# A change to a kernel

A Trainium2 kernel in raw Bass. Each change is traced through the code before it is run; then its result is given, and at the end why.

## The inputs

From the reference program:

~~~python
D_MODEL = 1024
BATCH = 1
SEQ = 1024
DEPTH = 1
DEC_BATCH = 8
DEC_SEQ = 1
PAST_LEN = 8192
PAGE_SIZE = 128
HEAD_DIM = 64
D_MIX = D_MODEL
SSD_HEADS = 8
SSD_D = SSD_HEADS * HEAD_DIM
SSD_GROUPS = 2
SSD_HEADS_PER_GROUP = SSD_HEADS // SSD_GROUPS
SSD_STATE = 128
SSD_CONV = 4
SSD_CONV_CH = SSD_D + 2 * SSD_GROUPS * SSD_STATE
SSD_CHUNK = 128
NSA_HEADS = 8
NSA_KV_HEADS = 2
NSA_GQA = NSA_HEADS // NSA_KV_HEADS
NSA_D = NSA_HEADS * HEAD_DIM
KV_D = NSA_KV_HEADS * HEAD_DIM
CMP_BLOCK = 64
CMP_HIDDEN = 128
SEL_BLOCK = 64
TOP_N = 16
WINDOW = 512
Q_BLOCK = 128
ROT_DIM = HEAD_DIM // 4
ROPE_THETA = 500000.0
N_EXPERTS = 64
TOP_K = 6
N_EXPERT_GROUPS = 8
TOPK_GROUPS = 4
D_EXPERT = 256
D_SHARED = 256
ROUTED_SCALE = 2.5
MOE_BLOCK = 128
DEEPNORM_ALPHA = (2.0 * DEPTH) ** 0.25
DEEPNORM_BETA = (8.0 * DEPTH) ** -0.25
LN_EPS = 1e-5
RMS_EPS = 1e-5
NEG = -1e30
FORCED_SCORE = 1e4
D_IN = sum(IN_SIZES)
kernel_name = 'hymba_ssd_nsa_moe_deepnorm_step'
~~~

The reference program's inputs, by name, type and shape:

~~~text
x_prompt: float32 [1, 1024, 1024]
x_sample: float32 [8, 1, 1024]
cache_kv_cmp: float32 [1, 640, 128, 2, 2, 64]
cache_kv_sel: float32 [1, 640, 128, 2, 2, 64]
page_table: int32 [8, 64]
cache_kv_win: float32 [1, 8, 512, 2, 2, 64]
state_ssm: float32 [1, 8, 8, 64, 128]
state_conv: float32 [1, 8, 3, 1024]
emb_ln_g: float32 [1024]
emb_ln_b: float32 [1024]
w_in: float32 [1, 1024, 2848]
conv_w: float32 [1, 4, 1024]
conv_b: float32 [1, 1024]
dt_bias: float32 [1, 8]
a_log: float32 [1, 8]
d_skip: float32 [1, 8]
ssd_norm_w: float32 [1, 512]
cmp_pe: float32 [1, 2, 64, 64]
cmp_w1: float32 [1, 2, 64, 64, 128]
cmp_b1: float32 [1, 2, 128]
cmp_w2: float32 [1, 2, 128, 64]
cmp_b2: float32 [1, 2, 64]
w_out: float32 [1, 1024, 1024]
ln1_g: float32 [1, 1024]
ln1_b: float32 [1, 1024]
router_w: float32 [1, 1024, 64]
router_bias: float32 [1, 64]
exp_w_gate: float32 [1, 64, 1024, 256]
exp_w_up: float32 [1, 64, 1024, 256]
exp_w_down: float32 [1, 64, 256, 1024]
sh_w_gate: float32 [1, 1024, 256]
sh_w_up: float32 [1, 1024, 256]
sh_w_down: float32 [1, 256, 1024]
ln2_g: float32 [1, 1024]
ln2_b: float32 [1, 1024]
~~~

## The kernel

This version passes the check below. Parts that the changes do not touch are left out, as marked.

~~~python
from contextlib import ExitStack
import numpy as np
import concourse.bass as bass
from concourse import mybir
F32 = mybir.dt.float32
I32 = mybir.dt.int32
U32 = mybir.dt.uint32
ALU = mybir.AluOpType
ACT = mybir.ActivationFunctionType
AX = mybir.AxisListType
P = 128
D = 1024
DC = D // P
SEQ = 1024
NT = SEQ // P
NS = 8
NTOK = SEQ + NS
# ... lines 18 to 20 left out
HD = 64
NH = 8
GQA = 4
RH = 8
KV = 256
# ... lines 26 to 28 left out
SCALE = HD ** -0.5
# ... lines 30 to 39 left out
    def sb(name, shape, dt=F32):
        t = ctx.enter_context(nc.sbuf_tensor(name, shape, dt))
        return t
    k.ident = sb("ident", [P, P])
    k.mask_le = sb("mask_le", [P, P])
    k.ones = sb("ones", [P, P])
    k.gd = sb("gd", [P, NT + 1, 32])
    return k
def project(nc, k, d):
    with ExitStack() as ctx:
        def sb(name, shape, dt=F32):
            return ctx.enter_context(nc.sbuf_tensor(name, shape, dt))
        def ps(name, shape):
            return ctx.enter_context(nc.psum_tensor(name, shape, F32))
        def sem(name):
            k.sems.append(ctx.enter_context(nc.semaphore(name)))
            return k.sems[-1]
# ... lines 57 to 68 left out
        pT = ps("pT", [P, 2, 512])
# ... lines 70 to 192 left out
        def _(g):
# ... lines 194 to 206 left out
        def _(pe):
            pe.sem_inc(hT_in_psum, 1)
            pe.sem_inc(heads_in_psum, 1)
            pe.wait_ge(consts, 16 * 9)
            def tile(t, R):
                pe.wait_ge(xn_ready, t + 1)
                pe.wait_ge(heads_out, t + 1)
                for c in range(DC):
                    last = nc.tensor.transpose(pT[:, c // 4, (c % 4) * P:(c % 4) * P + R],
                                               xn[0:R, c * P:(c + 1) * P], k.ident[0:R, 0:R])
                last.then_inc(hT_in_psum, 1)
# ... lines 218 to 249 left out
                nc.tensor.transpose(pKV[:, P:P + R], st[0:R, 1536:1664],
                                    k.ident[0:R, 0:R]).then_inc(heads_in_psum, 1)
# ... lines 252 to 258 left out
        def _(act):
            for free in (heads_out, qr_out, q_out, wg_out, xbc_out, z_out, conv_taken):
                act.sem_inc(free, 1)
            act.sem_inc(z_stored, 16)
# ... lines 263 to 265 left out
            def tile(t, R, xbc_dst, first=False):
                act.wait_ge(hT_in_psum, t + 2)
                for i in range(2):
                    last = nc.scalar.copy(hT[:, i * 4:i * 4 + 4, 0:R],
                                          pT[:, i, :].rearrange("p (c r) -> p c r", r=P)[:, :, 0:R])
                last.then_inc(hT_ready, 1)
                act.wait_ge(qr_out, t + 2)
                nc.scalar.copy(st[0:R, 0:512], pQ[0:R, :]).then_inc(q_out, 1)
# ... lines 274 to 276 left out
                nc.scalar.copy(xbc_dst, pX[:, :, :].rearrange("p b (c r) -> p (b c) r", r=P)[:, :, 0:R]
                               ).then_inc(xbc_out, 1)
# ... lines 279 to 285 stand in the diff
                act.wait_ge(z_stored, t * 16 + 16)
                nc.scalar.activation(zst[0:R, :], pZ[0:R, :], ACT.Silu).then_inc(z_out, 1)
            tile(0, P, k.xbcT[:, :, 3:3 + P], first=True)
# ... lines 289 to 292 left out
    def sb(name, shape, dt=F32):
        return ctx.enter_context(nc.sbuf_tensor(name, shape, dt))
    k.qT, k.qrT = sb("qT", [P, 4, NTOK]), sb("qrT", [P, 4, NTOK])
# ... lines 296 to 299 left out
    def sb(name, shape, dt=F32):
        return ctx.enter_context(nc.sbuf_tensor(name, shape, dt))
# ... lines 302 to 309 left out
def ssd(nc, k, d):
    with ExitStack() as ctx:
        def sb(name, shape, dt=F32):
            return ctx.enter_context(nc.sbuf_tensor(name, shape, dt))
        def ps(name, shape):
            return ctx.enter_context(nc.psum_tensor(name, shape, F32))
        def sem(name):
            k.sems.append(ctx.enter_context(nc.semaphore(name)))
            return k.sems[-1]
# ... lines 319 to 338 left out
        hx, ys = sb("hx", [P, 4, P]), sb("ys", [P, 4, NS])
# ... lines 340 to 342 left out
        pX, pB, pS, pY1, pY2 = (ps(n, [P, 512]) for n in ("ssd_pX", "ssd_pB", "ssd_pS", "ssd_pY1", "ssd_pY2"))
# ... lines 344 to 346 left out
        staged, in_psum, d_ready, exp_ready, m_ready = sem("staged"), sem("chunk_in_psum"), sem("d_ready"), sem("exp_ready"), sem("m_ready")
# ... lines 348 to 354 left out
        def _(sp):
# ... lines 356 to 373 left out
            sp.dma_start(zt[0:NS], d["z_silu"][SEQ:NTOK]).then_inc(z_loaded, 16)
# ... lines 375 to 396 left out
            def stage(c, u):
                nc.gpsimd.tensor_copy(prs_[u][:], pr[:, bass.ds(c, 1)].rearrange("p a k h -> p (a k) h"))
                nc.gpsimd.tensor_copy(cs_[u][:], cv[:, :, bass.ds(c * P, P)])
                g.drain().then_inc(staged, 1)
# ... lines 401 to 665 left out
GP = 32
# ... lines 667 to 671 left out
def compress(nc, k, d):
    with ExitStack() as ctx:
        def sb(name, shape, dt=F32):
            return ctx.enter_context(nc.sbuf_tensor(name, shape, dt))
        def ps(name, shape):
            return ctx.enter_context(nc.psum_tensor(name, shape, F32))
        def sem(name):
            k.sems.append(ctx.enter_context(nc.semaphore(name)))
            return k.sems[-1]
# ... lines 681 to 735 left out
            def step(b, h, x, n, last):
                sp.wait_ge(pages_used[x], n + 1)
                load_pages(sp, b, h, x, SP_PAGES, pages_loaded)
            groups(sp, step)
        @block.gpsimd
        def _(g):
            g.wait_ge(pt_loaded, 16)
            def step(b, h, x, n, last):
                g.wait_ge(pages_used[x], n + 1)
                load_pages(g, b, h, x, POOL_PAGES, pool_pages_loaded)
# ... lines 746 to 753 left out
        def _(pe):
# ... lines 755 to 765 left out
            def layer2(b):
                pe.wait_ge(kv_copied, b + 1)
                for h in range(2):
                    pe.wait_ge(hid_ready[h], b + 2)
                    at = h * GP * 2
# ... lines 771 to 777 left out
            def step(b, h, x, n, last):
                pe.wait_ge(pages_loaded[x], n * direct + direct + (PROMPT_DMAS if x == PX else 0))
                pe.wait_ge(pool_pages_loaded[x], n * pool + pool)
                pe.wait_ge(hid_ready[h], b + 1)
                layer1(x, h, lambda c, kv: cached[x][:, c, kv], 4 * GP)
                if h == 0 and not (isinstance(b, int) and b == 0):
                    layer2(b - 1)
# ... lines 785 to 787 left out
        def _(act):
            act.sem_inc(hid_ready[0], 1)
            for x in range(NB - 1):
                act.sem_inc(pages_used[x], 1)
# ... lines 792 to 804 left out
            def step(b, h, x, n, last):
                act.wait_ge(pages_used[x], n + 2)
                act.wait_ge(kv_in_psum, b + 1)
                silu(h, GP)
                with (act.If(last) if last is not None else ExitStack()):
                    load_pages(act, b + 1 + h, 1 - h, x, ACT_PAGES, pages_loaded)
            groups(act, step)
        @block.vector
        def _(v):
# ... lines 814 to 832 left out
def attend(nc, k, d):
    with ExitStack() as ctx:
        def sb(name, shape, dt=F32):
            return ctx.enter_context(nc.sbuf_tensor(name, shape, dt))
        def ps(name, shape):
            return ctx.enter_context(nc.psum_tensor(name, shape, F32))
        def sem(name):
            k.sems.append(ctx.enter_context(nc.semaphore(name)))
            return k.sems[-1]
        V = [sb(f"v_rows{br}", [P, NT, P]) for br in range(2)]
        K = [k.kselT, k.kwinT]
        diag, oldest = sb("mask_diag", [P, P]), sb("mask_oldest", [P, P])
# ... lines 845 to 851 stand in the diff
        nm, L, r = sb("neg_max", [P, 4]), sb("row_sum", [P, 4]), sb("gate_over_sum", [P, 4])
        Pc, PcT = sb("cmp_probs", [P, NT, P]), sb("cmp_probsT", [P, NT, P])
        mc, lc = sb("cmp_max", [P, NT, 8]), sb("cmp_sum", [P, NT, 8])
        pS = [ps(f"att_pS{u}", [P, 2, 512]) for u in range(2)]
        pT = ps("att_pT", [P, 2, 512])
        pO = [ps(f"att_pO{u}", [P, 512]) for u in range(2)]
# ... lines 858 to 868 stand in the diff
        NC_ = 8
        def branch(j):
            return j // 2, j % 2
        def first_key(t, br):
            return 0 if br == 0 else max(0, t - WIN_T) * P
        def keys(t, br):
            return (t + 1) * P - first_key(t, br)
        def pipeline(eng, t, stages):
            depth = len(stages) - 1
            def step(c, j, first):
                for i, stage in enumerate(stages):
                    if stage is None or (first and j - i < 0):
                        continue
                    stage(t, c if j - i >= 0 else c - 1, (j - i) % 4)
            for j in range(4):
                step(0, j, True)
            with eng.Fori(1, 4) as c:
                for j in range(4):
                    step(c, j, False)
            for j in range(depth):
                for i in range(j + 1, depth + 1):
                    if stages[i] is not None:
                        stages[i](t, 3, 4 + j - i)
        @block.sync
        def _(sp):
            for dst, src in ((diag, "mask_diag"), (oldest, "mask_neg"), (visn, "cmp_mask"), (vis, "cmp_vis"),
                             (spread, "spread16"), (slot, "slot_mask")):
# ... lines 896 to 900 left out
            sp.dma_start(d["x1"][NTOK:NTOK + P], zeros[:]).then_inc(filled, 16)
            sp.dma_start(d["acc"][NTOK:NTOK + P], zeros[:]).then_inc(filled, 16)
            for t in range(NT):
                sp.wait_ge(o_used, 16 * (t + 1) + 2)
                sp.dma_start(d["mix"][t * P:(t + 1) * P, 512:D], y[:, t]).then_inc(y_stored, 16)
            sp.wait_ge(y_stored, 16 * NT)
# ... lines 907 to 927 stand in the diff
                g.nop()
                nc.gpsimd.tensor_tensor(inv[:, j:j + 1], L[:, j:j + 1], minus_one[:], ALU.pow)
                g.drain()
# ... lines 931 to 967 stand in the diff
                pe.wait_ge(pt_copied, c * 4 + (t * 16 + j + 1))
                for i in range(keys(t, br) // P):
                    mm = nc.tensor.transpose(pT[:, i // 4, (i % 4) * P:(i % 4 + 1) * P], Pr[j % 2][:, i * P:(i + 1) * P],
                                             k.ident[:])
                mm.then_inc(t_done, 1)
            def values(t, c, j):
                br, gr = branch(j)
                k0, n = first_key(t, br) // P, keys(t, br) // P
                unit = c * 4 + (t * 16 + j)
                pe.wait_ge(pt_copied, unit + 2)
                pe.wait_ge(o_used, unit + 1)
                for i in range(n):
                    mm = nc.tensor.matmul(pO[j % 2][:, 0:P], PT[j % 2][:, i], V[br][:, k0 + i], start=(i == 0), stop=(i == n - 1))
                mm.then_inc(pv_done, 1)
# ... lines 982 to 992 left out
            for t in range(NT):
                if t >= 2:
# ... lines 995 to 1002 stand in the diff
            v.memset(kbd[:], 0.0)
# ... lines 1004 to 1012 left out
            def softmax_max(t, c, j):
# ... lines 1014 to 1020 stand in the diff
                v.drain()
                nc.vector.tensor_reduce(nm[:, j:j + 1], S[:, 0:n], AX.X, ALU.max, negate=True).then_inc(max_ready, 1)
            def add_out(t, c, j):
                br, gr = branch(j)
                unit = c * 4 + (t * 16 + j)
                v.wait_ge(pv_done, unit + 3)
                v.wait_ge(ratio_ready, unit + 1)
                ys = y[:, t, bass.ds(c * P + gr * HD, HD)]
                nc.vector.scalar_tensor_tensor(out=ys, in0=pO[j % 2][:, gr * HD:gr * HD + HD], scalar=r[:, j:j + 1], in1=ys,
                                               op0=ALU.mult, op1=ALU.add)
                v.drain().then_inc(o_used, 1)
            v.wait_ge(c_scores, 1)
            hs = Pc[:].rearrange("p t (h j) -> p t h j", j=16)
# ... lines 1034 to 1053 left out
            nc.vector.tensor_copy(PcT[:], pT[:].rearrange("p a (b q) -> p (a b) q", q=P))
            v.drain().then_inc(c_turned_sb, 1)
            for t in range(NT):
                v.wait_ge(c_out, t + 1)
                nc.vector.tensor_copy(y[:, t], pO[t % 2][:])
                v.drain().then_inc(y_start, 1)
            for t in range(NT):
                pipeline(v, t, (softmax_max, None, None, add_out))
        @block.scalar
        def _(act):
            act.sem_inc(pt_copied, 1)
            act.sem_inc(exp_free, 2)
            def exp(t, c, j):
                br, gr = branch(j)
                n = keys(t, br)
                act.wait_ge(max_ready, c * 4 + (t * 16 + j + 1))
                nc.scalar.activation(Pr[j % 2][:, 0:n], pS[j % 2][:].rearrange("p a b -> p (a b)")[:, 0:n], ACT.Exp,
                                     bias=nm[:, j:j + 1], accum_out=L[:, j:j + 1])
                act.drain().then_inc(exp_done, 1)
                act.sem_inc(exp_free, 1)
            def turned(t, c, j):
                br, gr = branch(j)
                unit = c * 4 + (t * 16 + j)
                n = keys(t, br) // P
                act.wait_ge(t_done, unit + 1)
                act.wait_ge(pv_done, unit + 1)
                nc.scalar.copy(PT[j % 2][:].rearrange("p a b -> p (a b)")[:, 0:n * P],
                               pT[:].rearrange("p a b -> p (a b)")[:, 0:n * P]).then_inc(pt_copied, 1)
            act.wait_ge(c_shift, 1)
            nc.scalar.activation(Pc[:], Pc[:], ACT.Exp, scale=SCALE).then_inc(c_exp, 1)
            for t in range(NT):
                pipeline(act, t, (exp, turned))
NJ = 16
QR = 32
PIECES = [None, (0, 0), (0, 1), (1, 0), (1, 1)]
def sample(nc, k, d):
    with ExitStack() as ctx:
        def sb(name, shape, dt=F32):
            return ctx.enter_context(nc.sbuf_tensor(name, shape, dt))
        def ps(name, shape):
            return ctx.enter_context(nc.psum_tensor(name, shape, F32))
        def sem(name):
            k.sems.append(ctx.enter_context(nc.semaphore(name)))
            return k.sems[-1]
# ... lines 1098 to 1108 left out
        W = QR + 1
        tile = [sb(f"kv_piece{u}", [P, W, 2, 2, HD]) for u in range(2)]
        prod = sb("prod", [P, 4 * W * HD])
        S, m, M = sb("piece_S", [P, 2, 4, W]), sb("piece_m", [P, 2, 4]), sb("piece_M", [P, 2, 4])
# ... lines 1113 to 1115 left out
        lj, Mj, wj = sb("l_joined", [32, 2, 2]), sb("M_joined", [32, 2, 2]), sb("w_joined", [32, 2, 2])
# ... lines 1117 to 1124 left out
        local_max, max_turned, max_joined, max_spread, p_ready, pv_done = (
            sem(n) for n in ("local_max", "max_turned", "max_joined", "max_spread", "p_ready", "pv_done"))
        last_head, prod_used = sem("last_head_multiplied"), sem("prod_used")
        idx_ready, shifted, expd, new_rows, stored, y_ready = (
            sem(n) for n in ("idx_ready", "shifted", "expd", "new_rows", "smp_stored", "y8_ready"))
# ... lines 1130 to 1132 left out
        def _(sp):
# ... lines 1134 to 1138 left out
            sp.dma_start(d["kv_win_sample"][:, 511, :], d["kv_win_all"][SEQ:NTOK]).then_inc(stored, 16)
# ... lines 1140 to 1152 left out
            sp.dma_start(d["mix"][SEQ:NTOK, 512:D], y.rearrange("p a b c -> p (a b c)")).then_inc(stored, 16)
            sp.wait_ge(stored, 48)
        @block.gpsimd
        def _(g):
            def gather(n):
                u = (n + 1) % 2
                if n:
                    g.wait_ge(pv_done, n)
                g.indirect_dma_start(tile[u][:, 0:QR].rearrange("p r a h e -> p (r a h e)"), None, d["cache_kv_sel"],
                                     bass.IndirectOffsetOnAxis(idx[:, n:n + 1], 0)).then_inc(gathered[u], 16)
# ... lines 1163 to 1181 left out
        def _(pe):
# ... lines 1183 to 1192 left out
            nc.tensor.transpose(pC[0:64, 0:P], sA[:], k.ident[:]).then_inc(pe_, 1)
# ... lines 1194 to 1197 left out
            nc.tensor.transpose(pC[:, 2 * P:2 * P + 64], sP[:], k.ident[0:64, 0:64]).then_inc(pe_, 1)
# ... lines 1199 to 1203 left out
            for b in range(NS):
                for gr in range(2):
                    at = b * 8 + gr * 4
# ... lines 1207 to 1212 left out
            for n, sel in enumerate(PIECES):
                hs, u, rows = (2, 0, QR + 1) if sel is None else (1, n % 2, QR)
                pe.wait_ge(local_max, n + 1)
                nc.tensor.transpose(pM[0:4 * hs, 0:P], m[:, 0:hs].rearrange("p h c -> p (h c)"), k.ident[:]).then_inc(max_turned, 1)
                pe.wait_ge(max_joined, n + 1)
                nc.tensor.transpose(pM[:, P:P + 4 * hs], mtx[0:4 * hs].rearrange("p a b -> p (a b)"),
                                    k.ident[0:4 * hs, 0:4 * hs]).then_inc(max_spread, 1)
# ... lines 1220 to 1228 left out
                mm.then_inc(pv_done, 1)
            pe.wait_ge(dve, 6)
            for c in range(4):
                for gr in range(2):
                    at = (c * 2 + gr) * HD
# ... lines 1234 to 1237 left out
        def _(act):
            act.wait_ge(shifted, 1)
            nc.scalar.activation(sP[:], sP[:], ACT.Exp, scale=SCALE, accum_out=st1[:, 1:2])
            act.drain().then_inc(expd, 1)
# ... lines 1242 to 1250 stand in the diff
            v.wait_ge(pe_, 1)
# ... lines 1252 to 1269 left out
            v.wait_ge(expd, 1)
# ... lines 1271 to 1314 left out
            def piece(n, u, heads, rows):
                hs = len(heads)
# ... lines 1317 to 1365 left out
            v.wait_ge(pv_done, len(PIECES))
# ... lines 1367 to 1376 left out
            v.wait_ge(expd, len(PIECES) + 2)
# ... lines 1378 to 1404 left out
NE, TOPK, NGRP, KGRP = 64, 6, 8, 4
NBLK = (NTOK * TOPK + NE * (P - 1)) // P + 1
MIN_BLK = NTOK * TOPK // P
FE = 256
def alloc_routing(nc, ctx, k):
    def sb(name, shape, dt=F32):
        return ctx.enter_context(nc.sbuf_tensor(name, shape, dt))
    k.toks = sb("slot_token", [P, P], I32)
    k.slot_w = sb("slot_weight", [P, NBLK])
    k.plan = sb("block_plan", [1, P], I32)
def route(nc, k, d):
    with ExitStack() as ctx:
        def sb(name, shape, dt=F32):
            return ctx.enter_context(nc.sbuf_tensor(name, shape, dt))
        def ps(name, shape):
            return ctx.enter_context(nc.psum_tensor(name, shape, F32))
        def sem(name):
            k.sems.append(ctx.enter_context(nc.semaphore(name)))
            return k.sems[-1]
# ... lines 1424 to 1428 left out
        acc = sb("acc_tile", [P, D])
        mT, xT = sb("mixT", [P, DC, P]), sb("x1T", [P, DC, P])
        hs, eg, hT = sb("sh_h", [P, FE]), sb("sh_e", [P, FE]), sb("sh_hT", [P, 2, P])
        stats, mv, rstd = sb("stats1", [P, 2, 6]), sb("mv1", [P, 2]), sb("rstd1", [P, 2])
        mhalf, eps = sb("mhalf1", [P, 1]), sb("eps1", [P, 1])
        sc_, bi = sb("scores", [P, NE]), sb("biased", [P, NE])
# ... lines 1435 to 1438 left out
        oh, ohw = sb("choice_oh", [P, TOPK, NE]), sb("choice_prod", [P, TOPK, NE])
        ws = sb("w_sum", [P, 2])
# ... lines 1441 to 1455 stand in the diff
        pR, pH = pRH[:, 0:P], pRH[:, P:3 * P]
        consts, mix_loaded, xr_loaded, mix_in_psum, mixT_ready, proj_done, in_used = (
            sem(n) for n in ("r_consts", "mix_loaded", "xr_loaded", "mix_in_psum", "mixT_ready", "proj_done", "in_used"))
        stats_ready, rstd_ready, x1_ready, x1_in_psum, x1T_ready, router_done, gu_done = (
# ... lines 1460 to 1470 stand in the diff
            step(-1, -1, 1, P, P, None)
            with eng.Fori(0, NT // 2 - 1) as i:
                for u in range(2):
                    step(i * 2 + u, i, u, P, P, P)
            step(NT - 2, NT // 2 - 1, 0, NS, P, P)
            step(NT - 1, NT // 2 - 1, 1, None, NS, P)
            step(NT, NT // 2, 0, None, None, NS)
        @block.sync
        def _(sp):
            def step(t, i, u, Rm, Rx, Rh):
                if Rm:
                    sp.wait_ge(mix_in_psum, t + 3)
                    sp.dma_start(mx[0:Rm], d["mix"][bass.ds(t * P + 2 * P, Rm)]).then_inc(mix_loaded, 16)
                    sp.wait_ge(in_used, t + 3)
                    sp.dma_start(xr[0:Rm], d["xres"][bass.ds(t * P + 2 * P, Rm)]).then_inc(xr_loaded, 16)
                if Rx:
                    sp.wait_ge(x1_ready, t + 2)
                    sp.dma_start(d["x1"][bass.ds(t * P + P, Rx)], xs[1 - u][0:Rx]).then_inc(x1_stored[1 - u], 16)
                if Rh:
                    sp.wait_ge(acc_ready, t + 2)
                    sp.dma_start(d["acc"][bass.ds(t * P, Rh)], acc[0:Rh]).then_inc(acc_stored, 16)
            step(-2, -1, 0, P, None, None)
            for dst_, src in ((gain, bcast(d["ln1_g"], [P, D])), (bias, bcast(d["ln1_b"], [P, D])),
# ... lines 1494 to 1496 left out
                              (sd, d["sh_down"].rearrange("(c p) n -> p c n", p=P)), (io64, d["iota"][:, 0:NE]), (io128, d["iota"]),
# ... lines 1498 to 1503 stand in the diff
        @block.gpsimd
        def _(g):
# ... lines 1506 to 1512 left out
                nc.gpsimd.tensor_tensor(rstd[0:R, 1:2], rstd[0:R, 0:1], mhalf[0:R, :], ALU.pow).then_inc(rstd_ready, 1)
# ... lines 1514 to 1519 stand in the diff
            pe.wait_ge(k.w_out_loaded, 16)
            def turn(src, R, done):
                for c in range(DC):
                    mm = nc.tensor.transpose(pT[:, c // 4, (c % 4) * P:(c % 4) * P + R], src[0:R, c * P:(c + 1) * P],
                                             k.ident[0:R, 0:R])
                mm.then_inc(done, 1)
            def step(t, i, u, Rm, Rx, Rh):
# ... lines 1527 to 1565 left out
            pe.wait_ge(dv, 1)
            m2 = mask[:].rearrange("p t e -> p (t e)")
            for i, (a, b) in enumerate(((0, 512), (512, (NT + 1) * NE))):
                nc.tensor.matmul(pT[:, i, 0:b - a], lt[:], m2[:, a:b], start=True, stop=True)
                mm = nc.tensor.matmul(pO[:, i, 0:b - a], k.ones[:], m2[:, a:b], start=True, stop=True)
# ... lines 1571 to 1583 stand in the diff
                for n in range(2):
                    nc.scalar.copy(dst[:, n * 4:n * 4 + 4, 0:R], pT[:, n, :].rearrange("p (c r) -> p c r", r=P)[:, :, 0:R])
                act.drain().then_inc(done, 1)
            def step(t, i, u, Rm, Rx, Rh):
                if Rm:
                    act.wait_ge(mix_in_psum, t + 4)
                    turned(mT, Rm, mixT_ready)
                if Rh:
                    act.wait_ge(h_in_psum, t + 1)
                    nc.scalar.copy(hT[:, :, 0:Rh], pH.rearrange("p (c r) -> p c r", r=P)[:, :, 0:Rh]).then_inc(hT_ready, 1)
                if Rx:
                    act.wait_ge(x1_in_psum, t + 2)
                    turned(xT, Rx, x1T_ready)
                    act.wait_ge(gu_done, t + 2)
                    nc.scalar.activation(eg[0:Rx], pG[0:Rx, 0:FE], ACT.Exp, scale=-1.0).then_inc(exp_ready, 1)
                    act.wait_ge(router_done, t + 2)
                    act.wait_ge(r_free, t + 2)
                    nc.scalar.activation(sc_[0:Rx], pR[0:Rx, 0:NE], ACT.Exp, scale=-1.0).then_inc(scores_ready, 1)
            pipeline(act, step)
        @block.vector
        def _(v):
            v.sem_inc(in_used, 1)
            v.sem_inc(acc_ready, 1)
            v.sem_inc(r_free, 1)
            v.sem_inc(x1_stored[0], 16)
            v.sem_inc(x1_stored[1], 16)
# ... lines 1610 to 1619 stand in the diff
            def norm(t, half, xs, stored, R):
                v.wait_ge(proj_done, t + 1)
# ... lines 1622 to 1648 left out
            def choose(t, R):
# ... lines 1650 to 1687 left out
                nc.vector.tensor_tensor(oh[0:R], i3, e3(ef[0:R, bass.ds(t, 1)].rearrange("p a c -> p c a"), [R, TOPK, NE]),
                                        ALU.is_equal)
                v.drain()
                nc.vector.tensor_reduce(mask[0:R, bass.ds(t, 1)].rearrange("p a e -> p (a e)"),
# ... lines 1692 to 1698 stand in the diff
                v.drain()
# ... lines 1700 to 1709 left out
            def step(t, i, u, Rm, Rx, Rh):
                if Rh:
                    add_shared(t, xs[u], Rh)
                if Rm:
                    norm(t + 2, i + 1, xs[u], x1_stored[u], Rm)
                if Rx:
                    hidden(t + 1, Rx)
                    choose(t + 1, Rx)
            pipeline(v, step)
            v.drain().then_inc(dv, 1)
            v.wait_ge(pp, 1)
# ... lines 1721 to 1748 left out
            v.drain().then_inc(dv, 1)
            nc.vector.tensor_tensor(dst[:], dst[:], e3(nbl[:].rearrange("p (a e) -> p a e", a=1), [P, NT + 1, NE]), ALU.add)
            v.drain()
            for t in range(NT + 1):
                nc.vector.tensor_tensor(oh[:], e3(io64[:].rearrange("p (a e) -> p a e", a=1), [P, TOPK, NE]),
                                        e3(ef[:, t].rearrange("p (c a) -> p c a", a=1), [P, TOPK, NE]), ALU.is_equal)
                v.drain()
                nc.vector.tensor_tensor(oh[:], oh[:], e3(dst[:, t].rearrange("p (a e) -> p a e", a=1), [P, TOPK, NE]), ALU.mult)
# ... lines 1757 to 1779 stand in the diff
            nc.vector.tensor_scalar(half_counts[:, 0:NBLK // 2], io64[0:1, 0:NBLK // 2], 2.0, incl[0:1, NE - 1:NE], ALU.mult, ALU.is_lt)
            v.drain()
            nc.vector.tensor_reduce(ws[0:1, 0:1], half_counts[:, 0:NBLK // 2], AX.X, ALU.add)
            v.drain()
# ... lines 1784 to 1797 stand in the diff
            return ctx.enter_context(nc.sbuf_tensor(name, shape, dt))
        def ps(name, shape):
            return ctx.enter_context(nc.psum_tensor(name, shape, F32))
        def sem(name):
            k.sems.append(ctx.enter_context(nc.semaphore(name)))
            return k.sems[-1]
# ... lines 1804 to 1809 left out
        pT = ps("e_pT", [P, 2, 512])
        pG, pY = two(ps, "e_pG", [P, 512]), two(ps, "e_pY", [P, 2, 512])
# ... lines 1812 to 1821 left out
        def _(sp):
# ... lines 1823 to 1839 left out
        def _(g):
# ... lines 1841 to 1846 left out
            def add(n, u, first=False):
                if not first:
                    g.wait_ge(y_added, n * 16)
                    g.sem_inc(ysb_free, 1)
# ... lines 1851 to 1877 left out
        def _(pe):
            pe.sem_inc(x_turned, 2)
            pe.sem_inc(gu_done, 2)
            pe.sem_inc(down_done, 2)
            nb = number_of_blocks(pe)
            def turn(n, i, u):
                pe.wait_ge(gathered[u], i * 16 + 16)
                x8 = xg[u][:].rearrange("s (p c) -> s c p", c=DC)
                for c in range(DC):
                    mm = nc.tensor.transpose(pT[:, c // 4, (c % 4) * P:(c % 4 + 1) * P], x8[:, c], k.ident[:])
                mm.then_inc(x_turned, 1)
# ... lines 1889 to 1961 left out
def finish(nc, k, d):
    with ExitStack() as ctx:
        def sb(name, shape, dt=F32):
            return ctx.enter_context(nc.sbuf_tensor(name, shape, dt))
        def sem(name):
            k.sems.append(ctx.enter_context(nc.semaphore(name)))
            return k.sems[-1]
        gain, bias = sb("ln2_g_sb", [P, D]), sb("ln2_b_sb", [P, D])
        acc, out = sb("f_acc", [P, NT + 1, D]), sb("f_out", [P, NT + 1, D])
# ... lines 1971 to 1976 left out
        rows = [P] * NT + [NS]
# ... lines 1978 to 2009 left out
        def _(act):
# ... lines 2011 to 2015 left out
        def _(v):
# ... lines 2017 to 2088 left out
FORMS = {
    "y_prompt": (SEQ, D), "y_sample": (NS, D), "kv_cmp_prompt": (SEQ, KV), "kv_sel_prompt": (SEQ, KV),
    "kv_win_prompt": (512, KV), "ssm_prompt": (NH * HD, P), "conv_prompt": (3, D), "kv_cmp_sample": (NS, KV),
    "kv_sel_sample": (NS, KV), "kv_win_sample": (NS, 512, KV), "ssm_sample": (NS, NH * HD, P),
    "conv_sample": (NS, 3, D),
# ... lines 2094 to 2100 stand in the diff
    inv = (500000.0 ** (-np.arange(RH, dtype=np.float32) / RH)).astype(np.float32)
    pos = np.concatenate([np.arange(SEQ), np.full(P, PAST)]).astype(np.float32)
    ang = pos[:, None] * inv[None]
# ... lines 2104 to 2112 left out
def laid_out(a):
    cols = np.cumsum([0, 512, 1024, 8, 512, 128, 128, 128, 128, 128, 128, 24])
    z, xbc, dt, q, kc, vc, ks, vs, kw, vw, g = (np.arange(cols[n], cols[n + 1]) for n in range(11))
    pair = np.array([g_ * GQA + c for c in range(GQA) for g_ in range(2)])
# ... lines 2117 to 2145 left out
        for step in steps[6:]:
# ... lines 2147 to 2167 left out
~~~

## The check

Each version is built for the chip and then run in the instruction-level simulator with its race detector on. The run must end, and the outputs must be finite and agree with the reference within bounds. A version can fail by a data race, a semaphore race, a deadlock, NaN or inf, wrong values, a read of memory that it has not written, or a refusal by the build. The simulator fills memory that was never written with NaN and refuses most reads of bytes that still belong to an earlier tile.

## Change 1, to the kernel above

~~~diff
--- before.py
+++ after.py
@@ -279,7 +279,7 @@
                 act.wait_ge(heads_in_psum, t + 2)
                 at = bass.ds(t * P, R)
                 nc.scalar.copy(k.qT[:, :, at], pT[:, 0, :].rearrange("p (c r) -> p c r", r=P)[:, :, 0:R])
-                nc.scalar.copy(k.qrT[:, :, at], pT[:, 1, :].rearrange("p (c r) -> p c r", r=P)[:, :, 0:R])
+                nc.scalar.activation(k.qrT[:, :, at], pT[:, 1, :].rearrange("p (c r) -> p c r", r=P)[:, :, 0:R], ACT.Copy, scale=SCALE)
                 nc.scalar.copy(k.kselT[:, at], pKV[:, 0:R])
                 nc.scalar.copy(k.kwinT[:, at], pKV[:, P:P + R]).then_inc(heads_out, 1)
                 act.wait_ge(z_done, t + 1)
@@ -845,7 +845,6 @@
         visn, vis = sb("cmp_mask", [P, NT, 16]), sb("cmp_vis", [P, NT, 16])
         spread, slot = sb("spread16", [16, P]), sb("slot_mask", [P, 8])
         kbd, vbd = sb("kc_blockdiag", [P, 32]), sb("vc_blockdiag", [P, 512])
-        qst = [sb(f"q_staged{g}", [P, P]) for g in range(2)]
         Pr = [sb(f"probs{u}", [P, SEQ]) for u in range(2)]
         PT = [sb(f"probsT{u}", [P, NT, P]) for u in range(2)]
         y = sb("nsa_y", [P, NT, 512])
@@ -858,11 +857,11 @@
         consts = sem("att_consts")
         c_scores, c_shift, c_exp, c_probs, c_turned, c_turned_sb, c_out, y_start = (
             sem(n) for n in ("c_scores", "c_shift", "c_exp", "c_probs", "c_turned", "c_turned_sb", "c_out", "y_start"))
-        staged, s_done, max_ready, exp_done, t_done, pt_copied, pv_done, o_used = (
-            sem(n) for n in ("q_is_staged", "s_done", "max_ready", "exp_done", "t_done", "pt_copied", "pv_done", "o_used"))
+        s_done, max_ready, exp_done, t_done, pt_copied, pv_done, o_used = (
+            sem(n) for n in ("s_done", "max_ready", "exp_done", "t_done", "pt_copied", "pv_done", "o_used"))
         y_stored, y_free = sem("nsa_y_stored"), sem("vbd_ready")
         exp_free, ratio_ready = sem("exp_free"), sem("ratio_ready")
-        scale, minus_one, inv = sb("q_scale", [P, P]), sb("minus_one", [P, 1]), sb("inv_sum", [P, 4])
+        minus_one, inv = sb("minus_one", [P, 1]), sb("inv_sum", [P, 4])
         zeros_ready, filled = sem("zeros_ready"), sem("slots_filled")
         zeros = sb("zero_rows", [P, D])
         block = ctx.enter_context(nc.Block())
@@ -907,21 +906,9 @@
             sp.wait_ge(filled, 32)
         @block.gpsimd
         def _(g):
-            g.memset(qst[0][:], 0.0)
-            g.memset(qst[1][:], 0.0)
             g.memset(zeros[:], 0.0)
-            g.memset(scale[:], SCALE)
             g.memset(minus_one[:], -1.0)
             g.drain().then_inc(zeros_ready, 1)
-            def stage(t, c):
-                g.wait_ge(s_done, c * 4 + (t * 16 + 4))
-                g.nop()
-                for gr in range(2):
-                    rows = slice(gr * 64, gr * 64 + 64)
-                    nc.gpsimd.tensor_tensor(qst[gr][rows, :],
-                                            k.qrT[rows, bass.ds(c, 1), t * P:(t + 1) * P].rearrange("p a n -> p (a n)"),
-                                            scale[rows, :], ALU.mult)
-                g.drain().then_inc(staged, 1)
             def ratio(t, c, j):
                 br, gr = branch(j)
                 g.wait_ge(exp_done, c * 4 + (t * 16 + j + 1))
@@ -931,37 +918,34 @@
                 nc.gpsimd.tensor_tensor(r[:, j:j + 1], k.gd[:, t, bass.ds(c * 2 + ((br + 1) * 8 + gr), 1)], inv[:, j:j + 1],
                                         ALU.mult)
                 g.drain().then_inc(ratio_ready, 1)
-            def pair(t, c, before):
-                stage(t, c)
-                if before is not None:
-                    ratio(*before, 3)
+            for t in range(NT):
+                if t:
+                    ratio(t - 1, 3, 3)
                 for j in range(3):
-                    ratio(t, c, j)
-            for t in range(NT):
-                pair(t, 0, (t - 1, 3) if t else None)
+                    ratio(t, 0, j)
                 with g.Fori(1, 4) as c:
-                    pair(t, c, (t, c - 1))
+                    ratio(t, c - 1, 3)
+                    for j in range(3):
+                        ratio(t, c, j)
             ratio(NT - 1, 3, 3)
         @block.tensor
         def _(pe):
-            pe.sem_inc(s_done, 4)
             pe.sem_inc(pv_done, 2)
             pe.wait_ge(consts, 16 * NC_)
             nc.tensor.matmul(pT[:, 0, 0:P], spread[:], k.vc_p[:].rearrange("p h e -> p (h e)"), start=True,
                              stop=True).then_inc(c_turned, 1)
             def scores(t, c, j):
-                br, gr = branch(j)
+                br, _ = branch(j)
                 k0, n = first_key(t, br), keys(t, br)
+                pe.wait_ge(exp_free, c * 4 + (t * 16 + j + 2))
                 for i in range(0, n, 512):
                     w = min(512, n - i)
-                    mm = nc.tensor.matmul(pS[j % 2][:, i // 512, 0:w], qst[gr][:], K[br][:, k0 + i:k0 + i + w],
-                                          start=True, stop=True)
-                mm.then_inc(s_done, 1)
-            def scores_staged(t, c, j):
-                if j == 0:
-                    pe.wait_ge(staged, c + (t * 4 + 1))
-                pe.wait_ge(exp_free, c * 4 + (t * 16 + j + 1))
-                scores(t, c, j)
+                    for gr in range(2):
+                        rows = slice(gr * 64, gr * 64 + 64)
+                        mm = nc.tensor.matmul(pS[gr][:, i // 512, 0:w],
+                                              k.qrT[rows, c, t * P:(t + 1) * P], K[br][rows, k0 + i:k0 + i + w], start=True, stop=True)
+                        if i + w == n:
+                            mm.then_inc(s_done, 1)
             def turn(t, c, j):
                 br, gr = branch(j)
                 pe.wait_ge(exp_done, c * 4 + (t * 16 + j + 1))
@@ -995,8 +979,17 @@
                     pe.wait_ge(y_start, t - 1)
                 nc.tensor.matmul(pO[t % 2][:], PcT[:, t], vbd[:], start=True, stop=True).then_inc(c_out, 1)
             pe.wait_ge(y_start, NT)
-            for t in range(NT):
-                pipeline(pe, t, (scores_staged, turn, values))
+            units = [(t, c, j) for t in range(NT) for c in range(4) for j in range(4)]
+            for n, (t, c, j) in enumerate(units):
+                if j % 2 == 0:
+                    scores(t, c, j)
+                if n >= 1:
+                    turn(*units[n - 1])
+                if n >= 2:
+                    values(*units[n - 2])
+            turn(*units[-1])
+            values(*units[-2])
+            values(*units[-1])
         @block.vector
         def _(v):
             v.sem_inc(o_used, 2)
@@ -1014,7 +1007,7 @@
                 br, gr = branch(j)
                 n = keys(t, br)
                 S = pS[j % 2][:].rearrange("p a b -> p (a b)")
-                v.wait_ge(s_done, c * 4 + (t * 16 + j + 5))
+                v.wait_ge(s_done, c * 4 + (t * 16 + j + 1))
                 nc.vector.tensor_tensor(S[:, n - P:n], S[:, n - P:n], diag[:], ALU.add)
                 if br == 1 and t >= WIN_T:
                     nc.vector.tensor_tensor(S[:, 0:P], S[:, 0:P], oldest[:], ALU.add)
@@ -1242,9 +1235,9 @@
             for n, sel in enumerate(PIECES):
                 act.wait_ge(shifted, n + 2)
                 hs, rows = (2, QR + 1) if sel is None else (1, QR)
-                nc.scalar.activation(S[:, 0:hs, :, 0:rows], S[:, 0:hs, :, 0:rows], ACT.Exp, scale=SCALE).then_inc(expd, 1)
+                nc.scalar.activation(S[:, 0:hs, :, 0:rows], S[:, 0:hs, :, 0:rows], ACT.Exp).then_inc(expd, 1)
             act.wait_ge(shifted, len(PIECES) + 2)
-            nc.scalar.activation(wj[:], wj[:], ACT.Exp, scale=SCALE).then_inc(expd, 1)
+            nc.scalar.activation(wj[:], wj[:], ACT.Exp).then_inc(expd, 1)
         @block.vector
         def _(v):
             v.wait_ge(consts, 16 * (NC_ - 1))
@@ -1441,15 +1434,13 @@
         mask, pre, dst = sb("chosen", [P, NT + 1, NE]), sb("tokens_before", [P, NT + 1, NE]), sb("dest_all", [P, NT + 1, NE])
         cmp_, nbl, incl = sb("cnt_cmp", [P, NE, 16]), sb("n_blocks_e", [P, NE]), sb("blocks_incl", [P, NE])
         dstf = sb("dest_f", [P, NT + 1, TOPK])
-        chosen_w = sb("choice_weight", [P, NT + 1, TOPK])
-        blkf, slotf = sb("dest_block", [P, NT + 1, TOPK]), sb("dest_in_block", [P, NT + 1, TOPK])
+        dest = sb("dest_slot", [P, NT + 1, TOPK], I32)
+        choice = sb("token_and_weight", [P, NT + 1, TOPK, 2])
         tokf = sb("tok_f", [P, NT + 1])
-        in_block = [sb(f"block_oh{u}", [P, TOPK, 2, NBLK]) for u in range(2)]
-        at_slot = [sb(f"slot_oh{u}", [P, TOPK, P]) for u in range(2)]
-        vacant = sb("vacant", [P, NBLK])
         ip, ble, be = sb("iota_p", [P, 1]), sb("blk_cmp", [P, NE]), sb("blk_expert", [P, 1])
         half_counts = sb("half_counts", [1, NE])
         io128 = sb("slot_in_block", [P, P])
+        empty, slots = sb("empty_slots", [NBLK, P, 2]), sb("slot_rows", [NBLK, P, 2])
         pT = ps("r_pT", [P, 2, 512])
         pO, pD = ps("r_pO", [P, 2, 512]), ps("r_pD", [P, 2, 512])
         pRH, pG = ps("r_pRH", [P, 512]), ps("r_pG", [P, 512])
@@ -1460,11 +1451,11 @@
             sem(n) for n in ("r_stats", "r_rstd", "x1_ready", "x1_in_psum", "x1T_ready", "router_done", "gu_done"))
         exp_ready, h_ready, h_in_psum, hT_ready, down_done, acc_ready, acc_stored, r_free = (
             sem(n) for n in ("r_exp", "sh_h_ready", "sh_h_in_psum", "sh_hT_ready", "sh_down_done", "acc_ready", "acc_stored", "router_read"))
-        dv, pp, choices_ready, placed = (sem(n) for n in ("d_steps", "p_steps", "choice_onehots", "placed"))
+        dv, pp, zero_stored, dest_ready, scattered, slots_loaded = (
+            sem(n) for n in ("d_steps", "p_steps", "zero_stored", "dest_ready", "scattered", "slots_loaded"))
         scores_ready = sem("scores_ready")
         x1_stored = [sem(f"x1_stored{u}") for u in range(2)]
         block = ctx.enter_context(nc.Block())
-        rows_of = [P] * NT + [NS]
         def pipeline(eng, step, begun=False):
             if not begun:
                 step(-2, -1, 0, P, None, None)
@@ -1498,6 +1489,13 @@
                               (lt, d["mask_lt"]), (thr, d["block_starts"]), (tokf, d["token_ids"]), (ip, d["iota_p"])):
                 sp.dma_start(dst_[:] if not isinstance(dst_, bass.AP) else dst_, src).then_inc(consts, 16)
             pipeline(sp, step, begun=True)
+            sp.wait_ge(dv, 1)
+            sp.dma_start(d["slot_rows"].rearrange("(n s) a -> n (s a)", s=P), empty[:].rearrange("n s a -> n (s a)")
+                         ).then_inc(zero_stored, 16)
+            sp.wait_ge(scattered, 16 * TOPK * (NT + 1))
+            sp.wait_ge(zero_stored, 16)
+            sp.dma_start(slots[:].rearrange("n s a -> n (s a)"), d["slot_rows"].rearrange("(n s) a -> n (s a)", s=P)
+                         ).then_inc(slots_loaded, 16)
             sp.wait_ge(x1_stored[0], 16 * (NT // 2 + 2))
             sp.wait_ge(x1_stored[1], 16 * (NT // 2 + 1))
             sp.wait_ge(acc_stored, 16 * (NT + 2))
@@ -1514,6 +1512,13 @@
             with g.Fori(0, NT) as t:
                 inv_std(t, P)
             inv_std(NT, NS)
+            g.wait_ge(zero_stored, 16)
+            for t in range(NT + 1):
+                g.wait_ge(dest_ready, t + 1)
+                R = P if t < NT else NS
+                for c in range(TOPK):
+                    g.indirect_dma_start(d["slot_rows"], bass.IndirectOffsetOnAxis(dest[0:R, t, c:c + 1], 0),
+                                         choice[0:R, t, c], None).then_inc(scattered, 16)
         @block.tensor
         def _(pe):
             pe.sem_inc(mix_in_psum, 1)
@@ -1571,13 +1576,10 @@
             mm.then_inc(pp, 1)
             pe.wait_ge(dv, 2)
             nc.tensor.transpose(pR[0:1], be[:], k.ident[:]).then_inc(pp, 1)
-            for t, R in enumerate(rows_of):
-                pe.wait_ge(choices_ready, t + 1)
-                for c in range(TOPK):
-                    mm = nc.tensor.matmul(pG[:, 0:2 * NBLK], at_slot[t % 2][0:R, c],
-                                          in_block[t % 2][0:R, c].rearrange("p a n -> p (a n)"),
-                                          start=(t == 0 and c == 0), stop=(t == NT and c == TOPK - 1))
-                mm.then_inc(placed, 1)
+            pe.wait_ge(slots_loaded, 16)
+            for a in range(2):
+                mm = nc.tensor.transpose(pG[:, a * P:a * P + NBLK], slots[:, :, a], k.ident[0:NBLK, 0:NBLK])
+            mm.then_inc(pp, 1)
         @block.scalar
         def _(act):
             def turned(dst, R, done):
@@ -1610,10 +1612,13 @@
             v.sem_inc(acc_stored, 16)
             v.memset(mask[:], 0.0)
             v.memset(ef[:], 0.0)
-            v.memset(chosen_w[:], 0.0)
+            v.memset(choice[:], 0.0)
+            v.memset(empty[:], 0.0)
             v.wait_ge(consts, 16 * 13)
             v.drain()
-            nc.vector.tensor_scalar(tokf[:], tokf[:], 1.0, None, ALU.add)
+            nc.vector.tensor_scalar(empty[:, :, 0], io128[0:NBLK], float(NTOK), None, ALU.add)
+            for c in range(TOPK):
+                nc.vector.tensor_copy(choice[:, :, c, 0], tokf[:])
             v.drain()
             def e3(ap, shape):
                 return bcast(ap, shape)
@@ -1692,7 +1697,7 @@
                                         oh[0:R].rearrange("p c e -> p e c"), AX.X, ALU.add)
                 nc.vector.tensor_tensor(ohw[0:R], oh[0:R], e3(sc_[0:R].rearrange("p (a e) -> p a e", a=1), [R, TOPK, NE]), ALU.mult)
                 v.drain().then_inc(r_free, 1)
-                wt = chosen_w[0:R, bass.ds(t, 1)].rearrange("p a c -> p (a c)")
+                wt = choice[0:R, bass.ds(t, 1), :, 1].rearrange("p a c -> p (a c)")
                 nc.vector.tensor_reduce(wt, ohw[0:R], AX.X, ALU.add)
                 v.drain()
                 nc.vector.tensor_reduce(ws[0:R, 0:1], wt, AX.X, ALU.add)
@@ -1757,23 +1762,7 @@
                 v.drain()
                 nc.vector.tensor_reduce(dstf[:, t], oh[:], AX.X, ALU.add)
                 v.drain()
-            nc.vector.tensor_scalar(blkf[:], dstf[:], 1.0 / P, (P - 1) / (2.0 * P), ALU.mult, ALU.subtract)
-            v.drain()
-            nc.vector.tensor_scalar(blkf[:], blkf[:], 12582912.0, None, ALU.add)
-            v.drain()
-            nc.vector.tensor_scalar(blkf[:], blkf[:], 12582912.0, None, ALU.subtract)
-            v.drain()
-            nc.vector.scalar_tensor_tensor(out=slotf[:], in0=blkf[:], scalar=-float(P), in1=dstf[:], op0=ALU.mult, op1=ALU.add)
-            v.drain()
-            for t, R in enumerate(rows_of):
-                if t >= 2:
-                    v.wait_ge(placed, t - 1)
-                for c in range(TOPK):
-                    nc.vector.tensor_scalar(at_slot[t % 2][0:R, c], io128[0:R], slotf[0:R, t, c:c + 1], None, ALU.is_equal)
-                    for a, value in enumerate((tokf[0:R, t:t + 1], chosen_w[0:R, t, c:c + 1])):
-                        last = nc.vector.tensor_scalar(in_block[t % 2][0:R, c, a], io128[0:R, 0:NBLK], blkf[0:R, t, c:c + 1],
-                                                       value, ALU.is_equal, ALU.mult)
-                last.then_inc(choices_ready, 1)
+                nc.vector.tensor_copy(dest[:, t], dstf[:, t]).then_inc(dest_ready, 1)
             v.wait_ge(pp, 2)
             nc.vector.tensor_copy(k.plan[:, 0:NBLK], pR[0:1, 0:NBLK])
             nc.vector.tensor_copy(k.plan[:, P - 1:P], incl[0:1, NE - 1:NE])
@@ -1784,14 +1773,9 @@
             nc.vector.tensor_tensor(ws[0:1, 1:2], incl[0:1, NE - 1:NE], ws[0:1, 0:1], ALU.subtract)
             v.drain()
             nc.vector.tensor_copy(k.plan[:, P - 3:P - 1], ws[0:1, 0:2])
-            v.wait_ge(placed, NT + 1)
-            nc.vector.tensor_copy(k.slot_w[:], pG[:, NBLK:2 * NBLK])
-            nc.vector.tensor_scalar(vacant[:], pG[:, 0:NBLK], 0.0, None, ALU.is_equal)
-            nc.vector.tensor_scalar(ip[:], ip[:], float(NTOK + 1), None, ALU.add)
-            v.drain()
-            nc.vector.tensor_scalar(vacant[:], vacant[:], ip[:, 0:1], -1.0, ALU.mult, ALU.add)
-            v.drain()
-            nc.vector.tensor_tensor(k.toks[:, 0:NBLK], vacant[:], pG[:, 0:NBLK], ALU.add)
+            v.wait_ge(pp, 3)
+            nc.vector.tensor_copy(k.toks[:, 0:NBLK], pG[:, 0:NBLK])
+            nc.vector.tensor_copy(k.slot_w[:], pG[:, P:P + NBLK])
 def experts(nc, k, d):
     with ExitStack() as ctx:
         def sb(name, shape, dt=F32):
@@ -2094,7 +2078,7 @@
 }
 SCRATCH = {
     "xres": (NTOK, D), "z_silu": (NTOK, 512), "kv_win_all": (NTOK, KV), "mix": (NTOK, D), "x1": (NTOK + P, D),
-    "acc": (NTOK + P, D),
+    "acc": (NTOK + P, D), "slot_rows": (NBLK * P, 2),
 }
 def constants():
     i = np.arange(P)
~~~

### Trace

**1. The diff, hunk by hunk.**
- project: the ScalarE copy into `k.qrT` becomes an ACTIVATE Copy with `scale=SCALE`, PSUM `pT` to SBUF.
- attend allocations: `qst`, `scale` and the semaphore `staged` go.
- attend gpsimd: `stage` and `pair` go; the `ratio` calls stay.
- attend PE: `scores` writes `pS[0]` and `pS[1]` in one call from `k.qrT[rows, c, ...]`, with the wait on `exp_free` moved into it and raised from +1 to +2. The initial `sem_inc(s_done, 4)` goes. `pipeline(pe, t, ...)` becomes one flat list `units` over all t.
- attend vector: the wait on `s_done` drops from +5 to +1.
- sample ACT: two `Exp` lose `scale=SCALE`.
- route: the one-hot placement (`at_slot`, `in_block`, `placed`) becomes an indirect scatter to DRAM `slot_rows`, a reload into `slots`, and two transposes into `pG`.
- SCRATCH: `slot_rows` of `(NBLK * P, 2)`.

**2. The scaled copy.** The Trainium skill states that an ACTIVATE computes func(scale * in + bias) and that ScalarE may read PSUM, so the new operand is legal. attend multiplied `k.qrT` by `scale` before; now it does not. sample drops its scale in both `Exp`. Which query its pieces read stands in lines left out, so that match is not settled here.

**3. Score operands and banks.** For gr=0 the rows are 0:64 on both `k.qrT` and `K[br]`; for gr=1 they are 64:128. The outputs are `pS[0]` and `pS[1]`, each `[P, 2, 512]`, so two banks apiece. Can the two row tiles collide? The skill warns against different row tiles in one bank; these lie in different tensors with full banks. The old `qst` held zeros in the other half, so a 64-row contraction gives the same sums. `c` is a Python int in `units`, so `k.qrT[rows, c, ...]` needs no register.

**4. `s_done` and `exp_free`.** Let u = 16t + 4c + j. At u=0 the wait is `exp_free` >= 2, met by `act.sem_inc(exp_free, 2)`. At u=2 it is 4, so exps 0 and 1 have finished, and both `pS` are free. With `if i + w == n`, each gr increments once, so `s_done` is 2 after the pair: unit 0 waits 1, unit 1 waits 2. The gr=0 matmul comes first, so each value matches its own bank.

**5. `Pr` reuse.** Scores of u+1 now arrive before `turn(u-1)`. Can exp(u+1) overwrite `Pr` while `turn(u-1)` reads it? ScalarE runs exp(u), turned(u-1), exp(u+1), and turned(u-1) has `act.wait_ge(t_done, unit + 1)`, which is met only when turn(u-1) is complete. That line orders the two.

**6. `L`, `nm` and `r` reuse.** Removing `stage` removes a wait. Exp(u+4) writes column j of `L` that ratio(u) read. The vector order is add_out(u), then max(u+4), and add_out(u) has `v.wait_ge(ratio_ready, unit + 1)`. So exp(u+4), behind max_ready, follows ratio(u). ratio(u+4) follows the drain in add_out(u), so `r` holds too.

**7. Progress inside one t.** PE order: n=0 scores(0,1); n=1 turn(0); n=2 scores(2,3), turn(1), values(0); n=3 turn(2), values(1). scores(2,3) waits for exp(1), which needs max(1) and, on ScalarE, turned(0) only behind exp(1)'s own slot. turn(2) needs exp(2), hence max(2); vector runs max 0, 1, 2 before any add_out. At the middle, n=8: scores(8,9) needs exp(7), so max(7), behind add_out(3), which needs values(3), issued at n=5. This moves.

**8. The boundary between t=0 and t=1.** The vector engine still runs `pipeline(v, t, (softmax_max, None, None, add_out))` once per t. depth is 3, and the tail loop
`stages[i](t, 3, 4 + j - i)`
with i=3 issues add_out for units 13, 14 and 15 of t=0 before `softmax_max(1, 0, 0)`, which is unit 16. add_out(15) has `v.wait_ge(pv_done, unit + 3)`, that is 18. `pe.sem_inc(pv_done, 2)` gives 2, and values(0) to values(15) give 16 more, so values(15) must be complete.

Where does PE issue values(15)? In the flat list:
- n=15: turn(14), values(13).
- n=16: scores(16,17), waiting `exp_free` >= 18, met by exp(15); turn(15), met by exp(15); values(14), with pt_copied >= 16 from turned(14) and `o_used` >= 15 from add_out(12).
- n=17: `turn(*units[16])`, then `values(*units[15])`.

turn(16) has `pe.wait_ge(exp_done, c * 4 + (t * 16 + j + 1))` = 17. exp(16) waits `max_ready` >= 17, from softmax_max of unit 16. That instruction stands behind add_out(15) on the vector queue.

**9. Can anything break the ring?** values(15) stands behind turn(16) on PE, which waits for exp(16), which waits for max(16), which stands behind add_out(15), which waits for values(15). The waits are sequencer instructions in program order on each engine, so neither PE nor vector can pass its own. Other increments of `pv_done`, `exp_done` or `max_ready`: the printed ones are the initial 2 on `pv_done` and one per unit, with no spare. In the removed text, `pipeline(pe, t, (scores_staged, turn, values))` flushed turn(15) and values(15) before scores(16), which kept the engines' orders compatible. The flat list drops that flush on PE alone. ScalarE's tail only flushes turned(15), which finishes.

**10. Route, briefly.** Zero rows are stored behind `dv` >= 1; the scatters wait for `zero_stored`; the reload waits for 16 * 6 * 9 = 864 on `scattered`, the full count of 54 DMAs. NBLK = 14320 // 128 + 1 = 112, so `empty` and `slots` fit on 112 partitions, and the transposes end at column 240 of `pG`. `dest` is copied after a drain, and `dest_ready` precedes each scatter. No fault shows, and in any case this phase stands after attend.

**11. Weighing.** The ring of step 8 does not depend on timing: it closes at the first change of t on every schedule. Nothing found in project or in the first sixteen units of attend fails earlier; the sample scaling is unsettled but would matter only as values after a finished run. The forecast is a deadlock in attend, with PE at the wait of turn(16) and the vector engine at add_out(15).

Verdict before the run: it deadlocks (chance of passing: 3 in 100).

### Result

The version deadlocked.

~~~text
DeadlockException: Deadlock detected!
simulate(): machine quiescent with 8 timeline(s) still parked — deadlock:
  Core 0: ACT waits for DVE, DVE waits for PE, PE waits for ACT.
  The program has branches, so an instruction said to be still to come may never run.
  Core 0: ACT is stuck at I-10165 (Activation, kernel.py:1063): max_ready (Sem191) is 16 and must be >= 17. DVE I-9247 (TensorReduce, kernel.py:1015) would add 1, but comes 5 instructions after I-9241, where DVE is stuck; 55 more instructions would add to it.
  Core 0: DVE is stuck at I-9241 (EventSemaphore, just before kernel.py:1022): pv_done (Sem195) is 17 and must be >= 18. PE I-7369 (Matmult, kernel.py:964) would add 1, but comes 4 instructions after I-7364, where PE is stuck; 112 more instructions would add to it.
  Core 0: PE is stuck at I-7364 (EventSemaphore, just before kernel.py:954): exp_done (Sem192) is 16 and must be >= 17. ACT I-10166 (Drain, just before kernel.py:1063) would add 1, but comes 1 instruction after I-10165, where ACT is stuck; 55 more instructions would add to it.
  Core 0: PL is stuck at I-6503 (TensorTensor, kernel.py:916): exp_done (Sem192) is 16 and must be >= 17. ACT I-10166 (Drain, just before kernel.py:1063) would add 1, but comes 1 instruction after I-10165, where ACT is stuck; 55 more instructions would add to it.
  Core 0: SP is stuck at I-6382 (DMACopy, kernel.py:904): o_used (Sem196) is 17 and must be >= 18. DVE I-9243 (Drain, just before kernel.py:1011) would add 1, but comes 2 ins
~~~

## Trying a fix

Steps 8 and 9 found this ring: PE at exp_done 16 of 17 in turn(16), ACT at max_ready 16 of 17, DVE at pv_done 17 of 18 in add_out(15). PE must again issue values(15) before turn(16), at every change of t.

~~~diff
--- before.py
+++ after.py
@@ -980,15 +980,16 @@
                 nc.tensor.matmul(pO[t % 2][:], PcT[:, t], vbd[:], start=True, stop=True).then_inc(c_out, 1)
             pe.wait_ge(y_start, NT)
-            units = [(t, c, j) for t in range(NT) for c in range(4) for j in range(4)]
-            for n, (t, c, j) in enumerate(units):
-                if j % 2 == 0:
-                    scores(t, c, j)
-                if n >= 1:
-                    turn(*units[n - 1])
-                if n >= 2:
-                    values(*units[n - 2])
-            turn(*units[-1])
-            values(*units[-2])
-            values(*units[-1])
+            for t in range(NT):
+                units = [(t, c, j) for c in range(4) for j in range(4)]
+                for n, (_, c, j) in enumerate(units):
+                    if j % 2 == 0:
+                        scores(t, c, j)
+                    if n >= 1:
+                        turn(*units[n - 1])
+                    if n >= 2:
+                        values(*units[n - 2])
+                turn(*units[-1])
+                values(*units[-2])
+                values(*units[-1])
         @block.vector
         def _(v):
~~~

PE now ends each t with turn(15), values(14), values(15), before the next scores pair, so add_out(15) gets its 18 and max(16) can follow. All counts per unit stay as they were, and the paired scores remain. No allocation changes. What remains is risk that the deadlock hid: the scaled queries in sample, whose score lines are left out, and the indirect scatters into slot_rows with their reload. Both look sound in the printed lines. Chance of passing: 85 in 100.

The patched version passed the check.

The run confirms that the boundary order was the fault and that nothing behind it fails the check; it was not run on a chip. The patch cures the ring and keeps the paired scores, but gives up PE's run across t. The cause's "PE must again issue values(15) before turn(16)" is too strong: a DVE loop over all units, with softmax_max(16) ahead of add_out(13), is another place to mend.

## Why change 1 failed

Each engine's waits hold in its program order, so the orders of all engines must fit together without a ring; this follows from the code and the message. PE's flat list crossed the change of t while DVE's `pipeline` still flushed there. Before change 1, `pipeline(pe, t, (scores_staged, turn, values))` flushed PE at the same place. A chip would hang too, since the same waits go to the engines.

The trace in hindsight. The forecast of a deadlock was right, and steps 8 and 9 decided it. Step 10 has false words, "Zero rows are stored". Column 0 of `empty` is `io128[0:NBLK]` plus `float(NTOK)`, so slot + 1032; only the weight column is zero. Its "this phase stands after attend" rests on call order that is not printed. Step 2's doubt about the sample scaling, which rested on left-out lines, is not settled by the deadlock. The patched version leaves sample as change 1 made it and passes, so the outputs there agree with the reference within bounds. No second fault showed.

To carry over. When one engine's software pipeline is flattened across an outer loop while its partners still flush at each outer step, write out every engine's order at the first boundary and look for a wait that stands behind work needing the next outer step.
